# A change to a kernel

A Trainium2 kernel in Tile. Each change is traced through the code before it is run; then its result is given, and at the end why.

## The inputs

From the reference program:

~~~python
D_MODEL = 1024
BATCH = 1
SEQ = 512
DEPTH = 2
DA_HEADS = 4
DA_QK_DIM = 64
DA_V_DIM = 2 * DA_QK_DIM
DA_ROT_DIM = DA_QK_DIM // 4
ROPE_THETA = 500000.0
Q_BLOCK = 128
RET_HEADS = 4
RET_QK_DIM = 32
RET_V_DIM = 2 * RET_QK_DIM
RET_THETA = 10000.0
RET_CHUNK = 128
POOL_GROUPS = 4
POOL_DIM = 64
POOL_WINDOWS = (2, 4, 8, 16)
DA_WIDTH = DA_HEADS * DA_V_DIM
RET_WIDTH = RET_HEADS * RET_V_DIM
POOL_WIDTH = POOL_GROUPS * POOL_DIM
MIX_WIDTH = DA_WIDTH + RET_WIDTH + POOL_WIDTH
SPLIT_SIZES = (DA_HEADS * 2 * DA_QK_DIM, DA_HEADS * 2 * DA_QK_DIM, DA_WIDTH,
               RET_HEADS * RET_QK_DIM, RET_HEADS * RET_QK_DIM, RET_WIDTH, RET_WIDTH,
               POOL_WIDTH)
IN_WIDTH = 2560
D_FF = 2816
CONV_WIDTH = 3
EPS = 1e-6
HEAD_DIM = 64
N_HEADS_TOTAL = D_MODEL // HEAD_DIM
N_SB_HEADS = N_HEADS_TOTAL // 4
DIL_GROUPS = ((128, 1), (512, 4), (2048, 16))
N_DIL_GROUPS = len(DIL_GROUPS)
HEADS_PER_GROUP = (N_HEADS_TOTAL - N_SB_HEADS) // N_DIL_GROUPS
def setup_inputs(seed=0):
    out = dict(first_inputs(seed))
    for name, value in second_inputs(seed + 1).items():
        if name != "x":
            out[name + "_2"] = value
    return out
def setup_inputs(seed=0):
    import zlib
    import numpy as np
    out = dict(_drawn_inputs(seed))
    spreads = {}
    factors = {'norm_ffn1_2': 4.159, 'norm_mix_2': 3.731, 'norm_ffn2_2': 4.237}
    for name, (base, spread) in spreads.items():
        noise = np.random.default_rng([zlib.crc32(name.encode()), seed]).standard_normal(out[name].shape)
        drawn = base * np.exp(spread * noise) if base else spread * noise
        out[name] = __import__('jax').numpy.asarray(drawn.astype(out[name].dtype))
    for name, factor in factors.items():
        out[name] = (out[name] * factor).astype(out[name].dtype)
    return out
~~~

## The kernel

This version passes the check below. Parts that the changes do not touch are left out, as marked.

~~~python
import math
from contextlib import ExitStack
import ml_dtypes
import numpy as np
import concourse.bass as bass
import concourse.tile as tile
from concourse import mybir
from concourse._compat import with_exitstack
F32 = mybir.dt.float32
F32R = mybir.dt.float32r
BF = mybir.dt.bfloat16
AF = mybir.ActivationFunctionType
OP = mybir.AluOpType
AX = mybir.AxisListType.X
L = 2
D = 1024
T = 512
NT = T // 128
KD = D // 128
FF = 2816
KF = FF // 128
EPS = 1e-6
NEG = -1e30
CHUNK = 1024
MM3 = 640
STAGES = [(kind, l) for l in range(L) for kind in ("mix1", "mlp1")]
STAGES += [(kind, l) for l in range(L) for kind in ("ffn1", "mix2", "ffn2")]
MIX_ORDER = (0, 1, 4, 5, 6, 7, 2, 3)
N_CHUNKS = {"mix1": 20 + 8, "mlp1": 2 * KF + KF, "ffn1": 3 * KF, "ffn2": 3 * KF, "mix2": 40 + 4 + 8}
class Stream:
    def __init__(self, nc, raw_pool, split_pool, n_raw, n_split):
        self.nc, self.raw_pool, self.split_pool = nc, raw_pool, split_pool
        self.n_raw, self.n_split = n_raw, n_split
        self.specs, self.raw, self.parts = [], {}, {}
        self.loaded = self.split = self.taken = 0
        self.done = set()
        self.oldest = 0
    def load_ahead(self):
        while self.loaded < len(self.specs) and self.loaded - self.split < self.n_raw:
            t = self.raw_pool.tile([128, CHUNK], F32, name="wraw")
            self.nc.sync.dma_start(t, self.specs[self.loaded])
            self.raw[self.loaded] = t
            self.loaded += 1
    def split_ahead(self):
        while self.split < len(self.specs) and self.split - self.oldest < self.n_split:
            self.load_ahead()
            t = self.raw.pop(self.split)
            hi = self.split_pool.tile([128, CHUNK], F32R, name="whi")
            lo = self.split_pool.tile([128, CHUNK], F32R, name="wlo")
            self.nc.scalar.activation(hi, t, AF.Copy)
            self.nc.vector.tensor_sub(lo, t, hi.bitcast(F32))
            self.parts[self.split] = (hi, lo)
            self.split += 1
            self.load_ahead()
    def take(self):
        i = self.taken
        self.taken += 1
        self.split_ahead()
        return i, self.parts[i]
    def release(self, i):
        self.done.add(i)
        del self.parts[i]
        while self.oldest in self.done:
            self.done.remove(self.oldest)
            self.oldest += 1
        self.split_ahead()
class Background:
    def __init__(self):
        self.work, self.credit = [], 0.0
class Block:
    def __init__(self, tc, ctx, a, out):
        self.tc, self.nc, self.a, self.out = tc, tc.nc, a, out
        pool = lambda name, bufs=1, **kw: ctx.enter_context(tc.tile_pool(name=name, bufs=bufs, **kw))
        self.const = pool("const")
        self.keep = pool("keep")
        self.small = pool("small", 4)
        self.gains = pool("gains", 2)
        self.sq = pool("sq", 1)
        raw, parts = pool("wraw", 3), pool("wparts", 4)
        self.psum = pool("psum", 4, space=bass.MemoryType.PSUM)
        ctx.enter_context(tc.manual_schedule())
        self.st = Stream(self.nc, raw, parts, 3, 4)
        self.bg, self.side = Background(), Background()
        self.pending, self.clock = [], 0.0
        self.dense_tag = "a"
        self.n_half = 4
    def tick(self, ns):
        self.clock += ns
        while self.pending and self.pending[0][0] <= self.clock:
            self.pending.pop(0)[2]()
        for b in (self.bg, self.side):
            b.credit += ns
            while b.work and b.credit > 0:
                b.credit -= self.step(b)
            if not b.work:
                b.credit = min(b.credit, 0.0)
    @staticmethod
    def step(b):
        try:
            return next(b.work[0])
        except StopIteration:
            b.work.pop(0)
            return 0.0
    def until(self, ready):
        while not ready():
            for b in (self.bg, self.side):
                if b.work:
                    self.step(b)
    def drain(self):
        self.until(lambda: not self.bg.work and not self.side.work)
    def bank(self, tag, name):
        return self.psum.tile([128, 512], F32, name=name, tag=tag)
    def flip(self):
        self.dense_tag = "b" if self.dense_tag == "a" else "a"
    def split_to(self, hi, lo, src, copy_from=None):
        self.nc.scalar.activation(hi, src, AF.Copy)
        self.nc.vector.tensor_sub(lo, src, hi.bitcast(F32))
    def rstd(self, out, ss, n):
        w = ss.shape[-1]
        self.nc.gpsimd.tensor_scalar(out, ss, 1.0 / n, EPS, op0=OP.mult, op1=OP.add)
        self.nc.gpsimd.tensor_tensor(out, out, self.mhalf[:, :w], op=OP.pow)
    def load_gain(self, src):
        g = self.gains.tile([128, D], F32, name="gain")
        self.nc.sync.dma_start(g, bass.AP(tensor=src.tensor, offset=src.offset, ap=[[0, 128], [1, D]]))
        return g
    def mm3a(self, ps, w, h, first, last):
        mm = self.nc.tensor.matmul
        mm(ps, w[0], h[0], start=first, stop=False)
        mm(ps, w[0], h[1], start=False, stop=False)
        mm(ps, w[1], h[0], start=False, stop=last)
    def mm3b(self, ps, h, w, first, last):
        mm = self.nc.tensor.matmul
        mm(ps, h[0], w[0], start=first, stop=False)
        mm(ps, h[0], w[1], start=False, stop=False)
        mm(ps, h[1], w[0], start=False, stop=last)
    def square_sum(self, acc, src, scale=1.0):
        s = self.sq.tile([128, 512], BF, name="sqs")
        self.nc.scalar.activation(s, src, AF.Square, scale=scale, accum_out=acc)
    def x_ready(self, t, n, ss):
        self.square_sum(ss[:, n:n + 1], self.X[:, t, n * 512:(n + 1) * 512])
    def new_h(self):
        self.H = (self.keep.tile([128, KD, T], F32R, name="h_hi"), self.keep.tile([128, KD, T], F32R, name="h_lo"))
    def x_rstd(self, ss):
        r = self.small.tile([128, 2], F32, name="rs")
        self.nc.gpsimd.tensor_add(r[:, 0:1], ss[:, 0:1], ss[:, 1:2])
        self.rstd(r[:, 1:2], r[:, 0:1], D)
        return r[:, 1:2]
    def scaled_rows(self, t, r, gain):
        parts = []
        for n in range(2):
            xn = self.small.tile([128, 512], F32, name="xn", bufs=4)
            self.nc.vector.scalar_tensor_tensor(xn, self.X[:, t, n * 512:(n + 1) * 512], r,
                                                gain[:, n * 512:(n + 1) * 512], op0=OP.mult, op1=OP.mult)
            parts.append(xn)
        return parts
    def to_h(self, t, parts, tag):
        nc = self.nc
        for n in range(2):
            p = self.psum.tile([128, 4, 128], F32, name="ph", tag=tag)
            for j in range(4):
                nc.tensor.transpose(p[:, j, :], parts[n][:, j * 128:(j + 1) * 128], self.ident)
            hi = self.H[0][:, 4 * n:4 * n + 4, t * 128:(t + 1) * 128]
            lo = self.H[1][:, 4 * n:4 * n + 4, t * 128:(t + 1) * 128]
            self.split_to(hi, lo, p)
    def later(self, ns, t, f):
        self.pending.append((self.clock + ns, t, f))
        self.pending.sort(key=lambda x: x[0])
    def flush(self, t):
        while True:
            i = next((i for i, x in enumerate(self.pending) if x[1] <= t), None)
            if i is None:
                return
            self.pending.pop(i)[2]()
    def fm(self, evacs, halves=False):
        tag = self.dense_tag
        blocks = []
        n = self.n_half if halves else 0
        if halves and n < len(evacs):
            self.fm(evacs[:n], True)
            return self.fm(evacs[n:])
        groups = [evacs] if halves else [[e] for e in evacs]
        for group in groups:
            got = []
            for e in group:
                if not halves:
                    got.append((self.st.take(), self.bank(tag, "pa"), e))
            if halves:
                for h in range(2):
                    self.flush(2 * h + 1)
                    for j, e in enumerate(group):
                        if h == 0:
                            got.append((self.st.take(), self.bank(tag, "pa"), e))
                        (i, w), ps, _ = got[j]
                        c = slice(h * 256, (h + 1) * 256)
                        self.fm_block(ps, w, c, 256)
                        if h == 1:
                            self.st.release(i)
                            got[j][2](ps)
            else:
                for (i, w), ps, e in got:
                    self.fm_block(ps, w, slice(0, 512), 512)
                    self.st.release(i)
                    e(ps)
    def fm_block(self, ps, w, c, n):
        for k in range(KD):
            wk = [x[:, k * 128:(k + 1) * 128] for x in w]
            self.mm3a(ps[:, c], wk, [x[:, k, c] for x in self.H], k == 0, k == KD - 1)
            self.tick(MM3 * n / 512)
    def tm(self, nk, width, rows, evac, tag, tail=0):
        per = CHUNK // width
        n_chunks = nk // per
        head = max(0, n_chunks - tail)
        ps = [self.psum.tile([128, width], F32, name="pb", tag=tag) for _ in range(NT)]
        def one(w, k, t):
            j = k % per
            wk = [x[:, j * width:(j + 1) * width] for x in w]
            self.mm3b(ps[t], rows(k, t), wk, k == 0, k == nk - 1)
            self.tick(MM3 * width / 512)
        for c in range(head):
            i, w = self.st.take()
            for k in range(c * per, (c + 1) * per):
                for t in range(NT):
                    one(w, k, t)
            self.st.release(i)
        if head == n_chunks:
            for t in range(NT):
                evac(t, ps[t])
            return
        got = [self.st.take() for _ in range(head, n_chunks)]
        for t in range(NT):
            for c, (i, w) in enumerate(got):
                for k in range((head + c) * per, (head + c + 1) * per):
                    one(w, k, t)
                if t == NT - 1 and c < 1:
                    self.st.release(i)
            evac(t, ps[t])
        for i, w in got[1:]:
            self.st.release(i)
    def finish(self, nk, rows, gain, scale=None, post=None, final=False):
        nc = self.nc
        gain = self.load_gain(gain)
        post = post if post is None else self.load_gain(post)
        first, last = self.dense_tag, ("b" if self.dense_tag == "a" else "a")
        ss = [self.small.tile([128, 2], F32, name=f"ss{t}", tag="ss", bufs=8) for t in range(NT)]
        if post is not None:
            y0 = [None] * NT
            ys = [self.small.tile([128, 4], F32, name=f"ys{t}", tag="ss", bufs=8) for t in range(NT)]
        def part0(t, ps):
            if post is None:
                x = self.X[:, t, :512]
                nc.vector.scalar_tensor_tensor(x, ps, scale, x, op0=OP.mult, op1=OP.add)
                self.x_ready(t, 0, ss[t])
            else:
                y0[t] = ps
                self.square_sum(ys[t][:, 0:1], ps)
        def part1(t, ps):
            if post is None:
                x = self.X[:, t, 512:]
                nc.vector.scalar_tensor_tensor(x, ps, scale, x, op0=OP.mult, op1=OP.add)
                normed(t)
                return
            self.square_sum(ys[t][:, 1:2], ps)
            nc.gpsimd.tensor_add(ys[t][:, 2:3], ys[t][:, 0:1], ys[t][:, 1:2])
            self.rstd(ys[t][:, 3:4], ys[t][:, 2:3], D)
            def add():
                for n, src in ((0, y0[t]), (1, ps)):
                    x = self.X[:, t, n * 512:(n + 1) * 512]
                    nc.vector.scalar_tensor_tensor(src, src, ys[t][:, 3:4], post[:, n * 512:(n + 1) * 512],
                                                   op0=OP.mult, op1=OP.mult)
                    nc.vector.tensor_add(x, x, src)
                    if n == 0:
                        self.x_ready(t, 0, ss[t])
                normed(t)
            self.later(1600, t, add)
        def normed(t):
            self.x_ready(t, 1, ss[t])
            r = self.x_rstd(ss[t])
            def rows_of_h():
                parts = self.scaled_rows(t, r, gain)
                if final:
                    for n in range(2):
                        nc.sync.dma_start(self.out[0, t * 128:(t + 1) * 128, n * 512:(n + 1) * 512], parts[n])
                else:
                    self.later(1800 if t < NT - 1 else math.inf, t, lambda: self.to_h(t, parts, first))
            self.later(2300 if post is None else 4300, t, rows_of_h)
        self.tm(nk, 512, rows, part0, first)
        if not final:
            self.new_h()
        self.tm(nk, 512, rows, part1, last, tail=3 if post is None else 4)
        self.dense_tag = last
        self.n_half = 4
        if final:
            self.flush(NT)
    def begin(self, gain):
# ... lines 295 to 298 left out
        rows = {}
        def chain(t):
            ss = self.small.tile([128, 2], F32, name="ss", tag="ss", bufs=8)
            for n in range(2):
                self.x_ready(t, n, ss)
            rows[t] = self.scaled_rows(t, self.x_rstd(ss), gain)
        def turn(t):
            self.to_h(t, rows.pop(t), "b")
            if t + 2 < NT:
                chain(t + 2)
# ... lines 309 to 312 left out
    def mlp(self, conv, next_gain, final, post=None):
        nc = self.nc
        hid = (self.phase.tile([128, KF, T], F32R, name="hid_hi"), self.phase.tile([128, KF, T], F32R, name="hid_lo"))
        acts = {}
        def put(f, h):
            nc.scalar.activation(hid[0][:, f], h, AF.Copy)
            nc.vector.tensor_sub(hid[1][:, f], h, hid[0][:, f].bitcast(F32))
        def swiglu(i, ps):
            f, up = divmod(i, 2)
            if not up:
                g = self.phase.tile([128, 512], F32, name="act", bufs=3)
                nc.scalar.activation(g, ps, AF.Silu)
                acts[f] = g
            else:
                g = acts.pop(f)
                nc.vector.tensor_mul(g, g, ps)
                put(f, g)
        def conv_gelu(i, ps):
            f, val = divmod(i, 2)
            cw, cb = conv
            c = self.phase.tile([128, 512], F32, name="cv", tag="act", bufs=3)
# ... lines 334 to 347 left out
        self.flip()
        rows = lambda k, t: [x[:, k, t * 128:(t + 1) * 128] for x in hid]
        self.finish(KF, rows, next_gain, scale=0.5, post=post, final=final)
    def mlp1(self, l, next_gain, final):
        nc, a = self.nc, self.a
        cw = self.phase.tile([128, 3, 2 * KF], F32, name="cw")
        cb = self.phase.tile([128, 2 * KF], F32, name="cb")
        nc.sync.dma_start(cw, a["conv_w"][l])
        nc.sync.dma_start(cb, a["conv_b"][l])
        post = a["norm_mlp_post"][l]
        self.mlp((cw, cb), next_gain, final, post)
    def ffn(self, l, next_gain, final):
        self.mlp(None, next_gain, final)
    def scratch(self, name):
        return self.phase.tile([128, 512], F32, name=name, tag="scr", bufs=self.n_scr)
    def spare(self, name):
        return self.small.tile([128, 512], F32, name=name, tag="xn", bufs=4)
    def rope(self, out, ps, mask, cos, sin):
        nc = self.nc
        sh = self.scratch("sh")
        nc.vector.stream_shuffle(sh, ps, mask)
        nc.vector.tensor_mul(out, ps, cos)
        nc.gpsimd.tensor_mul(sh, sh, sin)
        nc.gpsimd.tensor_add(out, out, sh)
    ROPE16 = [i ^ 8 if i < 16 else i for i in range(32)]
    ROPE32 = [i ^ 16 for i in range(32)]
    def fm_parts(self, tag, bufs):
        return [self.phase.tile([128, T], F32R, name=f"{tag}_{s}", tag=tag, bufs=bufs) for s in ("hi", "lo")]
    def load_masks(self):
        self.bg_tag = "b" if self.dense_tag == "a" else "a"
        w = sum(n for _, n in BF_CONSTS)
        t = self.phase.tile([128, w], BF, name="masks")
        self.nc.gpsimd.dma_start(t, self.a["c_bf"])
        at = 0
        for name, width in BF_CONSTS:
            setattr(self, name, t[:, at:at + width])
            at += width
    def mix1(self, l, next_gain, final):
        nc, a, ph = self.nc, self.a, self.phase
        self.n_scr = 8
        lam_init = 0.8 - 0.6 * math.exp(-0.3 * l)
        load = nc.sync.dma_start
        rope_da = ph.tile([128, 2, T], F32, name="rope_da")
        load(rope_da, a["c_rope16"])
        rope_da = rope_da[:, 0], rope_da[:, 1]
        lams = self.scratch("lams")[:, :256].rearrange("p (a d) -> p a d", a=4)
        s = a["lambdas"][l]
        load(lams, bass.AP(tensor=s.tensor, offset=s.offset, ap=[[0, 128], [64, 4], [1, 64]]))
        cols = ph.tile([128, 8], F32, name="cols")
        load(cols, a["mix_cols"][l])
        pw = ph.tile([128, 2, 128], F32, name="pw")
        band = ph.tile([128, 4, 128], F32, name="band")
        bedge = ph.tile([128, 2, 4, 16], F32, name="bedge")
        rope_q, rope_k = [[self.scratch(f"rope_{s}{j}") for j in range(2)] for s in "qk"]
        def late_loads():
            load = nc.gpsimd.dma_start
            self.load_masks()
            for src, tabs in (("c_rope_rq", rope_q), ("c_rope_rk", rope_k)):
                for j in range(2):
                    load(tabs[j], a[src][:, j])
            nc.gpsimd.memset(pw, 0.0)
            for s in range(2):
                p = slice(64 * s, 64 * s + 64)
                load(pw[p, :, p], a["pool_w"][l, p])
            load(band, a["c_band"])
            load(bedge, a["c_bedge"])
        post = a["norm_mix_post"][l]
        lam = ph.tile([128, 8], F32, name="lam")
        neglam = lam[:, 5:6]
        def lambdas():
            nc.vector.tensor_mul(lams[:, 0], lams[:, 0], lams[:, 1])
            nc.vector.tensor_mul(lams[:, 2], lams[:, 2], lams[:, 3])
            nc.vector.reduce_sum(lam[:, 0:1], lams[:, 0], axis=AX)
            nc.vector.reduce_sum(lam[:, 1:2], lams[:, 2], axis=AX)
            nc.scalar.activation(lam[:, 2:4], lam[:, 0:2], AF.Exp)
            nc.vector.tensor_sub(lam[:, 4:5], lam[:, 3:4], lam[:, 2:3])
            nc.vector.tensor_scalar(lam[:, 5:6], lam[:, 4:5], -lam_init, None, op0=OP.add)
            nc.vector.tensor_scalar(cols[:, 0:1], cols[:, 0:1], 1.0 - lam_init, None, op0=OP.mult)
        fm = {}
        mix = {}
        v_da = ph.tile([128, NT, 512], F32, name="v_da")
        vg = ph.tile([128, NT, 512], F32, name="vg")
        u = ph.tile([128, NT, 256], F32, name="u")
        def to_fm(name, mask, tab):
            def evac(ps):
                fm[name] = ph.tile([128, T], F32, name="fm" + name, tag="fm", bufs=7)
                self.rope(fm[name], ps, mask, *tab)
            return evac
        def to_tm(dst):
            def evac(t, ps):
                nc.scalar.activation(dst[:, t], ps, AF.Copy)
            return evac
        h_rows = lambda k, t: [x[:, k, t * 128:(t + 1) * 128] for x in self.H]
        da = lambda n: to_fm(n, self.ROPE16, rope_da)
        dense = self.dense_tag
        self.fm([da("q0"), da("k0"), da("q1"), da("k1")], halves=True)
        late_loads()
        lambdas()
        self.tm(KD, 512, h_rows, to_tm(v_da), dense, tail=1)
        attend = lambda h: self.bg.work.append(self.diff_attention(h, fm, v_da, neglam, cols[:, 0:1], mix))
        attend((0, 1))
        self.fm([to_fm("qr", self.ROPE32, rope_q), to_fm("kr", self.ROPE32, rope_k)])
        self.tm(KD, 512, h_rows, to_tm(vg), dense, tail=1)
        self.side.work.append(self.retention(fm, vg, cols[:, 2:4], mix))
        self.fm([da("q2"), da("k2")])
        self.tm(KD, 256, h_rows, to_tm(u), dense, tail=1)
        self.side.work.append(self.pooling(u, band, bedge, pw, cols[:, 4:6], mix))
        self.fm([da("q3"), da("k3")])
        attend((2, 3))
        def rows(k, t):
            k = MIX_ORDER[k]
            self.until(lambda: k in mix)
            return [x[:, t * 128:(t + 1) * 128] for x in mix[k]]
        self.finish(KD, rows, next_gain, post=post, final=final)
    def diff_attention(self, heads, fm, v, neglam, gcol, mix):
        nc = self.nc
        units = [(h, t) for h in heads for t in range(NT)]
        raw, e, at, rec, o = {}, {}, {}, {}, {}
        def scores(h, t):
            n = 128 * (t + 1)
            q, k = fm[f"q{h}"], fm[f"k{h}"]
            if t == 0:
                rec[h] = self.small.tile([128, NT, 2], F32, name="rec", bufs=3)
            st = self.small.tile([128, 8], F32, name="st")
            es = []
            for m in range(2):
                p = slice(64 * m, 64 * m + 64)
                ps = self.bank(self.bg_tag, "psc")
                d = ps[:, n - 128:n]
                nc.tensor.matmul(d, self.ident_bf, self.causal_qk, start=True, stop=False, skip_group_check=True)
                nc.tensor.matmul(ps[:, :n], q[p, n - 128:n], k[p, :n], start=False, stop=True, skip_group_check=True)
                nc.vector.reduce_max(st[:, m:m + 1], ps[:, :n], axis=AX, negate=True)
                es.append((ps, self.scratch("e")))
            nc.vector.tensor_scalar(st[:, 2:4], st[:, 0:2], 0.125, None, op0=OP.mult)
            for m in range(2):
                ps, x = es[m]
                nc.scalar.activation(x[:, :n], ps[:, :n], AF.Exp, bias=st[:, 2 + m:3 + m], scale=0.125,
                                     accum_out=st[:, 4 + m:5 + m])
            raw[h, t] = es, st
        def weigh(h, t):
            n = 128 * (t + 1)
            es, st = raw.pop((h, t))
            r = rec[h][:, t]
            nc.vector.reciprocal(r, st[:, 4:6])
            nc.vector.scalar_tensor_tensor(st[:, 6:7], r[:, 1:2], st[:, 4:5], neglam, op0=OP.mult, op1=OP.mult)
            x0, x1 = es[0][1], es[1][1]
            nc.vector.scalar_tensor_tensor(x0[:, :n], x1[:, :n], st[:, 6:7], x0[:, :n], op0=OP.mult, op1=OP.add)
            e[h, t] = x0
        def turn(h, t):
            n = 128 * (t + 1)
            x = e.pop((h, t))
            ps = self.bank(self.bg_tag, "pat")
            for b in range(t + 1):
                nc.tensor.transpose(ps[:, b * 128:(b + 1) * 128], x[:, b * 128:(b + 1) * 128], self.ident)
            y = self.scratch("at")
            nc.scalar.activation(y[:, :n], ps[:, :n], AF.Copy)
            at[h, t] = y
        def values(h, t):
            y = at.pop((h, t))
            if t == 0:
                o[h] = self.psum.tile([128, NT, 128], F32, name="po", tag=self.bg_tag)
            for b in range(t + 1):
                nc.tensor.matmul(o[h][:, t], y[:, b * 128:(b + 1) * 128], v[:, b, h * 128:(h + 1) * 128],
                                 start=b == 0, stop=b == t)
        def norm(h):
            x = self.spare("on").rearrange("p (t d) -> p t d", t=NT)
            nc.vector.tensor_mul(x, o.pop(h), rec[h][:, :, 0:1].to_broadcast([128, NT, 128]))
            s = self.spare("osq").rearrange("p (t d) -> p t d", t=NT)
            nc.gpsimd.tensor_mul(s, x, x)
            ms = self.small.tile([128, 2, NT], F32, name="oms")
            nc.vector.reduce_sum(ms[:, 0], s, axis=AX)
            self.rstd(ms[:, 1], ms[:, 0], 128)
            nc.gpsimd.tensor_mul(x, x, ms[:, 1, :, None].to_broadcast([128, NT, 128]))
            return x
        def store(h, x):
            ps = self.bank(self.bg_tag, "pot")
            for t in range(NT):
                nc.tensor.transpose(ps[:, t * 128:(t + 1) * 128], x[:, t], self.ident)
            mix[h] = self.fm_parts("mix", 16)
            self.split_scaled(mix[h], ps, gcol)
        normed = {}
        for i in range(len(units) + 5):
            if i < len(units):
                scores(*units[i])
            if 1 <= i <= len(units):
                weigh(*units[i - 1])
                yield 1100
            if 2 <= i < len(units) + 2:
                turn(*units[i - 2])
                yield 1100
            if 3 <= i < len(units) + 3:
                h, t = units[i - 3]
                values(h, t)
                if t == NT - 1:
                    normed[h] = norm(h)
                yield 1100
            if i >= 5:
                h, t = units[i - 5]
                if t == NT - 1:
                    store(h, normed.pop(h))
    def split_scaled(self, dst, ps, col):
        nc = self.nc
        nc.scalar.activation(dst[0], ps, AF.Identity, bias=0.0, scale=col)
        nc.vector.scalar_tensor_tensor(dst[1], ps, col, dst[0].bitcast(F32), op0=OP.mult, op1=OP.subtract)
    def retention(self, fm, vg, gcols, mix):
        nc = self.nc
        mm = nc.tensor.matmul
        q, k = fm["qr"], fm["kr"]
        sg = vg[:, :, 256:]
        nc.scalar.activation(sg, sg, AF.Silu)
        kt = self.scratch("kt")
        ps = self.bank(self.bg_tag, "pkt")
        for b in range(NT):
            nc.tensor.transpose(ps[:, b * 128:(b + 1) * 128], k[:, b * 128:(b + 1) * 128], self.ident)
        nc.scalar.activation(kt, ps, AF.Copy)
        yield 1500
        sd = []
        for h in range(4):
            p = slice(32 * h, 32 * h + 32)
            ps = self.psum.tile([128, NT, 128], F32, name="prs", tag=self.bg_tag)
            for b in range(NT):
                c = slice(b * 128, (b + 1) * 128)
                mm(ps[:, b], k[p, c], q[p, c], start=True, stop=True)
            x = self.spare("sd").rearrange("p (b t) -> p b t", b=NT)
            nc.vector.tensor_mul(x, ps, self.keep_kq[:, None, :].to_broadcast([128, NT, 128]))
            sd.append(x)
            yield 1500
        state = []
        for t in range(NT - 1):
            pst = self.psum.tile([128, 4, 64], F32, name="pst", tag=self.bg_tag)
            mm(pst, kt[:, t * 128:(t + 1) * 128], vg[:, t, :256], start=True, stop=True)
            x = self.phase.tile([128, 4, 64], F32, name="state", bufs=3)
            nc.gpsimd.memset(x, 0.0)
            for h in range(4):
                p = slice(32 * h, 32 * h + 32)
# ... lines 583 to 589 left out
        for j in range(2):
            o = self.psum.tile([128, 2, 4, 64], F32, name="pr", tag=self.bg_tag)
# ... lines 592 to 599 left out
            st = self.small.tile([128, 4, 8], F32, name="rst", bufs=2)
# ... lines 601 to 615 left out
        for c in range(2):
# ... lines 617 to 623 left out
            yield 1000
    def pooling(self, u, band, bedge, pw, gcols, mix):
        nc = self.nc
        pooled = []
        for c in range(2):
            ps = self.bank(self.bg_tag, "ppl")
            for s in range(2):
                g = 2 * c + s
                p = slice(64 * s, 64 * s + 64)
                for b in range(NT):
                    src = u[:, b, g * 64:(g + 1) * 64]
                    nc.tensor.matmul(ps[p, b * 128:(b + 1) * 128], src, band[:, g],
                                     start=b == 0, stop=True, skip_group_check=True)
                for b in range(NT):
                    src = u[:, max(b - 1, 0), g * 64:(g + 1) * 64]
                    nc.tensor.matmul(ps[p, b * 128:b * 128 + 16], src, bedge[:, int(b > 0), g],
                                     start=False, stop=True, skip_group_check=True)
                yield 2000
            x = self.scratch("pl")
            nc.scalar.activation(x, ps, AF.Copy)
            pooled.append(x)
        for c in range(2):
            ps = self.bank(self.bg_tag, "ppy")
            nc.tensor.matmul(ps, pw[:, c], pooled[c], start=True, stop=True)
            parts = self.fm_parts("mix", 16)
            self.split_scaled(parts, ps, gcols[:, c:c + 1])
            mix[6 + c] = parts
            yield 2000
    def mix2(self, l, next_gain, final):
        nc, a, ph = self.nc, self.a, self.phase
        self.n_scr = 8
        load = nc.gpsimd.dma_start
        self.load_masks()
        tri = ph.tile([128, 2, 128], F32, name="tri")
        load(tri, a["c_tri"])
        self.neg_tri, self.neg_ones = tri[:, 0], tri[:, 1]
        rope = ph.tile([128, 2, T], F32, name="rope")
        load(rope, a["c_rope16"])
        nc.scalar.preload_act_table_set("natural_log_exp_and_others")
        v = ph.tile([128, NT, 6, 3, 64], F32, name="v")
        nc.gpsimd.memset(v[:, :, :, 1], 1.0)
        v_sb = ph.tile([128, NT, 256], F32, name="v_sb")
        fm = {}
        new_fm = lambda name: ph.tile([128, T], F32, name="fm" + name, tag="fm", bufs=17)
        def dil(name):
            def evac(ps):
                fm[name] = new_fm(name)
                self.rope(fm[name], ps, self.ROPE16, rope[:, 0], rope[:, 1])
            return evac
        def plain(name, scale):
            def evac(ps):
                fm[name] = new_fm(name)
                nc.scalar.activation(fm[name], ps, AF.Copy, scale=scale)
            return evac
        def v_rows(g):
            def rows(k, t):
                return [self.tokens(x[:, k], g, t) for x in self.H]
            return rows
        def to_v(g):
            def evac(t, ps):
                nc.scalar.activation(v[:, t, 2 * g:2 * g + 2, 0::2], ps.rearrange("p (a b d) -> p a b d", a=2, b=2), AF.Copy)
            return evac
        def to_vsb(t, ps):
            nc.scalar.activation(v_sb[:, t], ps, AF.Copy)
        o_dil = (ph.tile([128, 2, T], F32R, name="od_hi"), ph.tile([128, 2, T], F32R, name="od_lo"))
        o_sb = (ph.tile([128, 2, T], F32R, name="os_hi"), ph.tile([128, 2, T], F32R, name="os_lo"))
# ... lines 690 to 695 left out
        self.fm([dil(n) for n in ("q1", "q3", "q5", "k1", "k3", "k5")])
        self.bg.work.append(self.dilated(1, fm, v, o_dil))
        self.fm([plain("sq0", 0.125), plain("sq1", 0.125), plain("sk0", 1.0), plain("sk1", 1.0)])
        self.tm(KD, 256, v_rows(0), to_vsb, tag, tail=1)
# ... lines 700 to 723 left out
        rows = lambda k, t: [x[:, t * 128:(t + 1) * 128] for x in y[k]]
        self.finish(KD, rows, next_gain, scale=1.0, final=final)
    @staticmethod
    def tokens(x, g, t):
        return x[:, t::4] if g else x[:, t * 128:(t + 1) * 128]
    def dilated(self, half, fm, v, o_dil):
        nc = self.nc
        done = {}
        for s in range(2):
# ... lines 733 to 736 left out
            mx = self.small.tile([128, 3, 4], F32, name="mx", bufs=2)
# ... lines 738 to 740 left out
            ps = self.psum.tile([128, 2, 256], F32, name="pm0", tag=self.bg_tag)
# ... lines 742 to 745 left out
            ps = self.psum.tile([128, 3, 128], F32, name="pm1", tag=self.bg_tag)
# ... lines 747 to 753 left out
            for g, mask in ((1, self.causal_qk), (2, self.resid_qk)):
                ps = self.psum.tile([128, 4, 128], F32, name="pm2", tag=self.bg_tag)
# ... lines 756 to 788 left out
            for g, mask in ((1, self.causal_kq), (2, self.resid_kq)):
                def fill(g=g, mask=mask):
                    ps = self.psum.tile([128, 4, 128], F32, name="pst", tag=self.bg_tag)
                    mm(ps, self.ident_bf, mask[:, None, :].to_broadcast([128, 4, 128]), True)
                    for t in range(NT):
                        mm(ps[:, t], self.tokens(k[g], g, t), self.tokens(q[g], g, t), False)
                    x = self.scratch("es").rearrange("p (t i) -> p t i", t=4)
                    nc.vector.tensor_sub(x, ps, m.rearrange("p (i t) -> p t i", t=4))
                    nc.scalar.activation(x, x, AF.Exp, scale=0.125)
                    return [(x[:, t], t, g, None) for t in range(NT)]
# ... lines 799 to 825 left out
    def stick(self, fm, v, o_sb):
# ... lines 827 to 829 left out
        for h in range(4):
# ... lines 831 to 853 left out
            for b in range(NT):
                n = T - 128 * b
                x = self.scratch("sw")
                nc.scalar.activation(x[:, :n], z[b], AF.Exp)
                w.append(x[:, :n])
            yield 5000
            if s == 0:
                po = self.bank(self.bg_tag, "pos")
            for b in range(NT):
                mm(po[p, b * 128:], v[:, b, h * 64:(h + 1) * 64], w[b], b == 0)
            if s == 1:
                self.split_to(o_sb[0][:, c], o_sb[1][:, c], po)
            yield 1000
GAIN = {"mix1": "norm_mix_pre", "mlp1": "norm_mlp_pre", "ffn1": "norm_ffn1_2", "mix2": "norm_mix_2", "ffn2": "norm_ffn2_2"}
@with_exitstack
def body(ctx, tc, a, out, stages):
    nc = tc.nc
    B = Block(tc, ctx, a, out)
    for kind, l in stages:
        B.st.specs += [a["w_" + kind][l, i] for i in range(N_CHUNKS[kind])]
    B.ident = B.const.tile([128, 128], F32, name="ident")
    nc.sync.dma_start(B.ident, a["c_ident"])
    B.mhalf = B.const.tile([128, 8], F32, name="mhalf")
    nc.vector.memset(B.mhalf, -0.5)
    B.X = B.const.tile([128, NT, D], F32, name="X")
    gains = [a[GAIN[kind]][l] for kind, l in stages] + [a["norm_final_2"]]
    B.begin(B.load_gain(gains[0]))
    for i, (kind, l) in enumerate(stages):
        with tc.tile_pool(name=f"ph{i}", bufs=1) as B.phase:
            f = B.ffn if kind in ("ffn1", "ffn2") else getattr(B, kind)
            f(l, gains[i + 1], i == len(stages) - 1)
BF_CONSTS = [("ident_bf", 128), ("causal_qk", 128), ("resid_qk", 128), ("window_qk", 256),
             ("causal_kq", 128), ("resid_kq", 128), ("window_kq", 256), ("strict_kq", 128), ("keep_kq", 128)]
def constants():
    c = {}
    i = np.arange(128)
    c["c_ident"] = np.eye(128, dtype=np.float32)
    q, k = i[:, None], i[None, :]
    masked = lambda ok: np.where(ok, 0.0, NEG)
    causal = masked(k <= q)
    resid = masked((k <= q) & (k % 4 == q % 4))
    window = np.concatenate([masked(k >= q), causal], axis=1)
    window_t = np.concatenate([causal.T, masked(k >= q).T], axis=1)
    strict_t = masked(k < q).T
    c["c_bf"] = np.concatenate([np.eye(128), causal, resid, window, causal.T, resid.T, window_t, strict_t,
                                 (k <= q).T],
                               axis=1).astype(ml_dtypes.bfloat16)
    c["c_tri"] = np.stack([-(q >= k).astype(np.float32), -np.ones((128, 128), np.float32)], axis=1)
    def rope(head, rot, theta):
        half = rot // 2
        inv = np.float32(theta) ** (-np.arange(0, rot, 2, dtype=np.float32) / np.float32(rot))
        ang = (np.arange(T, dtype=np.float32)[None, :] * inv.astype(np.float32)[:, None]).astype(np.float32)
        cos, sin = np.cos(ang.astype(np.float64)), np.sin(ang.astype(np.float64))
        tab = np.zeros((128, 2, T))
        tab[:, 0] = 1.0
        for p in range(128):
            d = p % head
            if d < rot:
                tab[p, 0] = cos[d % half]
                tab[p, 1] = -sin[d % half] if d < half else sin[d % half]
        return tab.astype(np.float32)
    c["c_rope16"] = rope(64, 16, 500000.0)
    r = rope(32, 32, 10000.0).astype(np.float64)
    gamma = (1.0 - 2.0 ** (-5.0 - np.arange(4)))[i // 32, None, None]
    t = np.arange(T)[None, None, :]
    c["c_rope_rq"] = (r * gamma ** t).astype(np.float32)
    c["c_rope_rk"] = (r * gamma ** -t.astype(np.float64) * 32 ** -0.5).astype(np.float32)
    band = np.zeros((128, 4, 128))
    edge = np.zeros((128, 2, 4, 16))
    for g, w in enumerate((2, 4, 8, 16)):
        for t in range(128):
            band[max(0, t - w + 1):t + 1, g, t] = 1.0 / w
            band[t, g, t] -= 1.0
        for t in range(w - 1):
            edge[:t + 1, 0, g, t] = 1.0 / (t + 1) - 1.0 / w
            edge[128 + t - w + 1:, 1, g, t] = 1.0 / w
    c["c_band"], c["c_bedge"] = band.astype(np.float32), edge.astype(np.float32)
    return c
def tiles_a(w):
    n = w.shape[2] // 128
    return w.reshape(L, KD, 128, n, 128).transpose(0, 3, 2, 1, 4).reshape(L, n, 128, CHUNK)
def tiles_b(w, width):
    per = CHUNK // width
    k, n = w.shape[1] // (128 * per), w.shape[2] // width
    return w.reshape(L, k, per, 128, n, width).transpose(0, 4, 1, 3, 2, 5).reshape(L, n * k, 128, CHUNK)
def arrange(inp):
    a = {}
    for name in ("x", "norm_mix_pre", "norm_mix_post", "norm_mlp_pre", "norm_mlp_post", "norm_ffn1_2", "norm_mix_2", "norm_ffn2_2", "norm_final_2"):
        a[name] = np.ascontiguousarray(inp[name])
    a["lambdas"] = np.stack([inp["lambda_" + n] for n in ("q1", "k1", "q2", "k2")], axis=1)
    w = inp["w_in"]
    fa = tiles_a(w)
    pair = lambda h: [fa[:, h:h + 1], fa[:, 4 + h:5 + h]]
    order = pair(0) + pair(1) + [tiles_b(w[:, :, 1024:1536], 512), fa[:, 12:14], tiles_b(w[:, :, 1792:2304], 512)]
    order += pair(2) + [tiles_b(w[:, :, 2304:], 256)] + pair(3)
    w_out = inp["w_out"].reshape(L, KD, 128, D)[:, MIX_ORDER].reshape(L, D, D)
    a["w_mix1"] = np.concatenate(order + [tiles_b(w_out, 512)], axis=1)
    def pairs(g, u):
        return np.stack([tiles_a(g), tiles_a(u)], axis=2).reshape(L, 2 * KF, 128, CHUNK)
    up = inp["w_up"]
    a["w_mlp1"] = np.concatenate([pairs(up[:, :, :FF], up[:, :, FF:]), tiles_b(inp["w_down"], 512)], axis=1)
    for n in ("1", "2"):
        a["w_ffn" + n] = np.concatenate([pairs(inp[f"ffn{n}_w_gate_2"], inp[f"ffn{n}_w_up_2"]),
                                         tiles_b(inp[f"ffn{n}_w_down_2"], 512)], axis=1)
    w = inp["w_in_2"]
    fa, order = tiles_a(w), []
    take = lambda n: order.append(fa[:, n:n + 1])
    for n in (0, 2, 4, 6, 8, 10):
        take(n)
    order += [tiles_b(w[:, :, 1536 + 256 * g:1792 + 256 * g], 256) for g in range(3)]
    for n in (1, 3, 5, 7, 9, 11, 18, 19, 20, 21):
        take(n)
    order.append(tiles_b(w[:, :, 2816:3072], 256))
    for n in range(24, 40):
        take(n)
    both = np.stack([inp["w_proj_dil_2"], inp["w_proj_sb_2"]], axis=1).reshape(L, 2, 2, 128, 4, 2, 128)
    order.append(both.transpose(0, 4, 3, 5, 1, 2, 6).reshape(L, 4, 128, CHUNK))
    a["w_mix2"] = np.concatenate(order + [tiles_b(inp["w_out_2"], 512)], axis=1)
    cw = inp["conv_w"].reshape(L, 3, 2, KF, 128).transpose(0, 4, 1, 3, 2)
    a["conv_w"] = np.ascontiguousarray(cw).reshape(L, 128, 3, 2 * KF)
    cb = inp["conv_b"].reshape(L, 2, KF, 128).transpose(0, 3, 2, 1)
    a["conv_b"] = np.ascontiguousarray(cb).reshape(L, 128, 2 * KF)
    cols = np.zeros((L, 128, 8), np.float32)
    cols[:, :, 0] = inp["diff_subln"]
    cols[:, :, 2:4] = inp["ret_norm"].reshape(L, 2, 128).transpose(0, 2, 1)
# ... lines 979 to 984 left out
def kernel(**inputs):
    import concourse.bacc as bacc
    from concourse.bass_utils import run_bass_kernel_spmd
    arrays = arrange({k: np.asarray(v) for k, v in inputs.items()})
    nc = bacc.Bacc("TRN2", target_bir_lowering=False, num_devices=1)
    a = {name: nc.dram_tensor(name, x.shape, mybir.dt.from_np(x.dtype), kind="ExternalInput").ap()
         for name, x in arrays.items()}
    out = nc.dram_tensor("out", (1, T, D), F32, kind="ExternalOutput").ap()
    with tile.TileContext(nc) as tc:
        body(tc, a, out, STAGES)
    r = run_bass_kernel_spmd(nc, [arrays], core_ids=[0])
    return r.results[0]["out"]
~~~

## The check

Each version is built for the chip and then run in the instruction-level simulator with its race detector on. The run must end, and the outputs must be finite and agree with the reference within bounds. A version can fail by a data race, a semaphore race, a deadlock, NaN or inf, wrong values, a read of memory that it has not written, or a refusal by the build. The simulator fills memory that was never written with NaN and refuses most reads of bytes that still belong to an earlier tile. Tile gives a tile its slot at its first write; tiles of one tag take their slots in the order in which the code first writes them, while other ready work may be reordered; a deadlock over slots is found when the kernel is built. The race detector takes semaphore waits and drains, with what follows from them, as order. Queue order serves between TensorE's matmuls and transposes, except in the row-tile case below; on another engine it does not order a compute instruction's write after an earlier compute instruction's read, whatever the distance. It also counts as data races, when nothing orders them, two engines on one PSUM bank and 32-partition quadrant, reads included; two matmuls from different row tiles of one tiling mode into one bank and quadrant; and two Pool instructions in which different Q7 cores both read or both write the same 16 partitions, the cores being counted from each operand's start partition. A wait on an engine's compute instruction covers its earlier compute instructions. Most reads of SBUF or PSUM bytes last written under another tensor's name are refused, padding included.

## Change 1, to the kernel above

~~~diff
--- before.py
+++ after.py
@@ -25,7 +25,7 @@
 MM3 = 640
 STAGES = [(kind, l) for l in range(L) for kind in ("mix1", "mlp1")]
 STAGES += [(kind, l) for l in range(L) for kind in ("ffn1", "mix2", "ffn2")]
-MIX_ORDER = (0, 1, 4, 5, 6, 7, 2, 3)
+MIX_ORDER = (4, 5, 6, 7, 0, 1, 2, 3)
 N_CHUNKS = {"mix1": 20 + 8, "mlp1": 2 * KF + KF, "ffn1": 3 * KF, "ffn2": 3 * KF, "mix2": 40 + 4 + 8}
 class Stream:
     def __init__(self, nc, raw_pool, split_pool, n_raw, n_split):
@@ -206,7 +206,7 @@
             wk = [x[:, k * 128:(k + 1) * 128] for x in w]
             self.mm3a(ps[:, c], wk, [x[:, k, c] for x in self.H], k == 0, k == KD - 1)
             self.tick(MM3 * n / 512)
-    def tm(self, nk, width, rows, evac, tag, tail=0):
+    def tm(self, nk, width, rows, evac, tag, tail=0, opens=False):
         per = CHUNK // width
         n_chunks = nk // per
         head = max(0, n_chunks - tail)
@@ -228,6 +228,8 @@
             return
         got = [self.st.take() for _ in range(head, n_chunks)]
         for t in range(NT):
+            if opens:
+                self.flush(max(1, t))
             for c, (i, w) in enumerate(got):
                 for k in range((head + c) * per, (head + c + 1) * per):
                     one(w, k, t)
@@ -373,18 +375,21 @@
     ROPE32 = [i ^ 16 for i in range(32)]
     def fm_parts(self, tag, bufs):
         return [self.phase.tile([128, T], F32R, name=f"{tag}_{s}", tag=tag, bufs=bufs) for s in ("hi", "lo")]
-    def load_masks(self):
+    def other_tag(self):
         self.bg_tag = "b" if self.dense_tag == "a" else "a"
-        w = sum(n for _, n in BF_CONSTS)
+    def load_masks(self, n):
+        consts = BF_CONSTS[:n]
+        w = sum(n for _, n in consts)
         t = self.phase.tile([128, w], BF, name="masks")
-        self.nc.gpsimd.dma_start(t, self.a["c_bf"])
+        self.nc.gpsimd.dma_start(t, self.a["c_bf"][:, :w])
         at = 0
-        for name, width in BF_CONSTS:
+        for name, width in consts:
             setattr(self, name, t[:, at:at + width])
             at += width
     def mix1(self, l, next_gain, final):
         nc, a, ph = self.nc, self.a, self.phase
-        self.n_scr = 8
+        self.n_scr = 10
+        self.other_tag()
         lam_init = 0.8 - 0.6 * math.exp(-0.3 * l)
         load = nc.sync.dma_start
         rope_da = ph.tile([128, 2, T], F32, name="rope_da")
@@ -398,12 +403,13 @@
         pw = ph.tile([128, 2, 128], F32, name="pw")
         band = ph.tile([128, 4, 128], F32, name="band")
         bedge = ph.tile([128, 2, 4, 16], F32, name="bedge")
-        rope_q, rope_k = [[self.scratch(f"rope_{s}{j}") for j in range(2)] for s in "qk"]
+        rope_q, rope_k = [], []
         def late_loads():
             load = nc.gpsimd.dma_start
-            self.load_masks()
+            self.load_masks(3)
             for src, tabs in (("c_rope_rq", rope_q), ("c_rope_rk", rope_k)):
                 for j in range(2):
+                    tabs.append(self.spare(src[2:] + str(j)))
                     load(tabs[j], a[src][:, j])
             nc.gpsimd.memset(pw, 0.0)
             for s in range(2):
@@ -430,7 +436,7 @@
         u = ph.tile([128, NT, 256], F32, name="u")
         def to_fm(name, mask, tab):
             def evac(ps):
-                fm[name] = ph.tile([128, T], F32, name="fm" + name, tag="fm", bufs=7)
+                fm[name] = ph.tile([128, T], F32, name="fm" + name, tag="fm", bufs=6)
                 self.rope(fm[name], ps, mask, *tab)
             return evac
         def to_tm(dst):
@@ -440,29 +446,30 @@
         h_rows = lambda k, t: [x[:, k, t * 128:(t + 1) * 128] for x in self.H]
         da = lambda n: to_fm(n, self.ROPE16, rope_da)
         dense = self.dense_tag
-        self.fm([da("q0"), da("k0"), da("q1"), da("k1")], halves=True)
+        def to_vg(t, ps):
+            nc.scalar.activation(vg[:, t, :256], ps[:, :256], AF.Copy)
+            nc.scalar.activation(vg[:, t, 256:], ps[:, 256:], AF.Silu)
+        self.tm(KD, 512, h_rows, to_vg, dense, tail=4, opens=True)
         late_loads()
         lambdas()
         self.tm(KD, 512, h_rows, to_tm(v_da), dense, tail=1)
-        attend = lambda h: self.bg.work.append(self.diff_attention(h, fm, v_da, neglam, cols[:, 0:1], mix))
-        attend((0, 1))
-        self.fm([to_fm("qr", self.ROPE32, rope_q), to_fm("kr", self.ROPE32, rope_k)])
-        self.tm(KD, 512, h_rows, to_tm(vg), dense, tail=1)
+        self.fm([da("q0"), da("k0")])
+        self.bg.work.append(self.diff_attention(fm, v_da, neglam, cols[:, 0:1], mix))
+        self.fm([da("q1"), da("k1"), to_fm("qr", self.ROPE32, rope_q), to_fm("kr", self.ROPE32, rope_k)])
         self.side.work.append(self.retention(fm, vg, cols[:, 2:4], mix))
         self.fm([da("q2"), da("k2")])
         self.tm(KD, 256, h_rows, to_tm(u), dense, tail=1)
         self.side.work.append(self.pooling(u, band, bedge, pw, cols[:, 4:6], mix))
         self.fm([da("q3"), da("k3")])
-        attend((2, 3))
         def rows(k, t):
             k = MIX_ORDER[k]
             self.until(lambda: k in mix)
             return [x[:, t * 128:(t + 1) * 128] for x in mix[k]]
         self.finish(KD, rows, next_gain, post=post, final=final)
-    def diff_attention(self, heads, fm, v, neglam, gcol, mix):
+    def diff_attention(self, fm, v, neglam, gcol, mix):
         nc = self.nc
-        units = [(h, t) for h in heads for t in range(NT)]
-        raw, e, at, rec, o = {}, {}, {}, {}, {}
+        units = [(h, t) for h in range(4) for t in range(NT)]
+        raw, e, at, rec, o, oms = {}, {}, {}, {}, {}, {}
         def scores(h, t):
             n = 128 * (t + 1)
             q, k = fm[f"q{h}"], fm[f"k{h}"]
@@ -506,18 +513,20 @@
             y = at.pop((h, t))
             if t == 0:
                 o[h] = self.psum.tile([128, NT, 128], F32, name="po", tag=self.bg_tag)
+                oms[h] = self.small.tile([128, 3, NT], F32, name="oms")
             for b in range(t + 1):
                 nc.tensor.matmul(o[h][:, t], y[:, b * 128:(b + 1) * 128], v[:, b, h * 128:(h + 1) * 128],
                                  start=b == 0, stop=b == t)
+            s = self.sq.tile([128, 512], BF, name="sqs")
+            nc.scalar.activation(s[:, :128], o[h][:, t], AF.Square, scale=rec[h][:, t, 0:1],
+                                 accum_out=oms[h][:, 0, t:t + 1])
+            if t == NT - 1:
+                self.rstd(oms[h][:, 1], oms[h][:, 0], 128)
         def norm(h):
-            x = self.spare("on").rearrange("p (t d) -> p t d", t=NT)
-            nc.vector.tensor_mul(x, o.pop(h), rec[h][:, :, 0:1].to_broadcast([128, NT, 128]))
-            s = self.spare("osq").rearrange("p (t d) -> p t d", t=NT)
-            nc.gpsimd.tensor_mul(s, x, x)
-            ms = self.small.tile([128, 2, NT], F32, name="oms")
-            nc.vector.reduce_sum(ms[:, 0], s, axis=AX)
-            self.rstd(ms[:, 1], ms[:, 0], 128)
-            nc.gpsimd.tensor_mul(x, x, ms[:, 1, :, None].to_broadcast([128, NT, 128]))
+            m = oms.pop(h)
+            nc.vector.tensor_mul(m[:, 2], m[:, 1], rec[h][:, :, 0])
+            x = self.scratch("on").rearrange("p (t d) -> p t d", t=NT)
+            nc.vector.tensor_mul(x, o.pop(h), m[:, 2, :, None].to_broadcast([128, NT, 128]))
             return x
         def store(h, x):
             ps = self.bank(self.bg_tag, "pot")
@@ -528,23 +537,24 @@
         normed = {}
         for i in range(len(units) + 5):
             if i < len(units):
+                while f"k{units[i][0]}" not in fm:
+                    yield 500
                 scores(*units[i])
             if 1 <= i <= len(units):
                 weigh(*units[i - 1])
-                yield 1100
+                yield 1300
             if 2 <= i < len(units) + 2:
                 turn(*units[i - 2])
-                yield 1100
+                yield 1300
             if 3 <= i < len(units) + 3:
-                h, t = units[i - 3]
-                values(h, t)
-                if t == NT - 1:
-                    normed[h] = norm(h)
-                yield 1100
-            if i >= 5:
-                h, t = units[i - 5]
-                if t == NT - 1:
-                    store(h, normed.pop(h))
+                values(*units[i - 3])
+                yield 1300
+            if 4 <= i < len(units) + 4 and units[i - 4][1] == NT - 1:
+                h = units[i - 4][0]
+                normed[h] = norm(h)
+            if 5 <= i < len(units) + 5 and units[i - 5][1] == NT - 1:
+                h = units[i - 5][0]
+                store(h, normed.pop(h))
     def split_scaled(self, dst, ps, col):
         nc = self.nc
         nc.scalar.activation(dst[0], ps, AF.Identity, bias=0.0, scale=col)
@@ -554,7 +564,6 @@
         mm = nc.tensor.matmul
         q, k = fm["qr"], fm["kr"]
         sg = vg[:, :, 256:]
-        nc.scalar.activation(sg, sg, AF.Silu)
         kt = self.scratch("kt")
         ps = self.bank(self.bg_tag, "pkt")
         for b in range(NT):
@@ -653,7 +662,8 @@
         nc, a, ph = self.nc, self.a, self.phase
         self.n_scr = 8
         load = nc.gpsimd.dma_start
-        self.load_masks()
+        self.load_masks(len(BF_CONSTS))
+        self.other_tag()
         tri = ph.tile([128, 2, 128], F32, name="tri")
         load(tri, a["c_tri"])
         self.neg_tri, self.neg_ones = tri[:, 0], tri[:, 1]
@@ -882,8 +892,8 @@
         with tc.tile_pool(name=f"ph{i}", bufs=1) as B.phase:
             f = B.ffn if kind in ("ffn1", "ffn2") else getattr(B, kind)
             f(l, gains[i + 1], i == len(stages) - 1)
-BF_CONSTS = [("ident_bf", 128), ("causal_qk", 128), ("resid_qk", 128), ("window_qk", 256),
-             ("causal_kq", 128), ("resid_kq", 128), ("window_kq", 256), ("strict_kq", 128), ("keep_kq", 128)]
+BF_CONSTS = [("ident_bf", 128), ("causal_qk", 128), ("keep_kq", 128), ("resid_qk", 128), ("window_qk", 256),
+             ("causal_kq", 128), ("resid_kq", 128), ("window_kq", 256), ("strict_kq", 128)]
 def constants():
     c = {}
     i = np.arange(128)
@@ -895,8 +905,7 @@
     window = np.concatenate([masked(k >= q), causal], axis=1)
     window_t = np.concatenate([causal.T, masked(k >= q).T], axis=1)
     strict_t = masked(k < q).T
-    c["c_bf"] = np.concatenate([np.eye(128), causal, resid, window, causal.T, resid.T, window_t, strict_t,
-                                 (k <= q).T],
+    c["c_bf"] = np.concatenate([np.eye(128), causal, (k <= q).T, resid, window, causal.T, resid.T, window_t, strict_t],
                                axis=1).astype(ml_dtypes.bfloat16)
     c["c_tri"] = np.stack([-(q >= k).astype(np.float32), -np.ones((128, 128), np.float32)], axis=1)
     def rope(head, rot, theta):
@@ -944,8 +953,8 @@
     w = inp["w_in"]
     fa = tiles_a(w)
     pair = lambda h: [fa[:, h:h + 1], fa[:, 4 + h:5 + h]]
-    order = pair(0) + pair(1) + [tiles_b(w[:, :, 1024:1536], 512), fa[:, 12:14], tiles_b(w[:, :, 1792:2304], 512)]
-    order += pair(2) + [tiles_b(w[:, :, 2304:], 256)] + pair(3)
+    order = [tiles_b(w[:, :, 1792:2304], 512), tiles_b(w[:, :, 1024:1536], 512)]
+    order += pair(0) + pair(1) + [fa[:, 12:14]] + pair(2) + [tiles_b(w[:, :, 2304:], 256)] + pair(3)
     w_out = inp["w_out"].reshape(L, KD, 128, D)[:, MIX_ORDER].reshape(L, D, D)
     a["w_mix1"] = np.concatenate(order + [tiles_b(w_out, 512)], axis=1)
     def pairs(g, u):
~~~

### Trace

1. Hunks in order.
- `MIX_ORDER` becomes (4,5,6,7,0,1,2,3).
- `tm` gains `opens`, flushing before each t of the tail.
- `load_masks(n)` loads a prefix of `c_bf`, and `other_tag` sets `bg_tag`.
- mix1 `n_scr` goes 8→10.
- The rope tables for qr/kr move from tag "scr" to tag "xn".
- Tag "fm" goes 7→6.
- The projections are reordered: vg first, then v_da, q0/k0, q1/k1/qr/kr, q2/k2, u, q3/k3. Silu moves into `to_vg`.
- One `diff_attention` covers four heads. Its sum of squares runs on ScalarE from PSUM, `oms` has 3 rows, `on` moves to scratch, and `norm` comes one iteration later.
- mix2 calls both helpers. `BF_CONSTS`, `c_bf` and `w_mix1` are reordered.

2. Does the weight stream match the calls? The new order is columns 1792:2304 (4 chunks), 1024:1536 (4), pair 0 (2), pair 1 (2), fa[12:14] (2), pair 2 (2), 2304: (2) and pair 3 (2), which is 20 chunks. The calls take vg, v_da, q0 k0, q1 k1 qr kr, q2 k2, u, q3 k3. Each tile meets its own weights. `w_out` is indexed by the same `MIX_ORDER` that `rows` uses, so this closes.

3. Masks. The concatenation is eye, causal, (k<=q).T, resid, window, causal.T, resid.T, window_t, strict_t, and the names list follows it. The prefix of 3 is 384 columns: ident_bf, causal_qk, keep_kq. The printed mix1 code reads only those. mix2 loads all 1408.

4. The opening `tm`: nk 8, width 512, per 2, 4 chunks, tail 4, head 0. Four takes need `split - oldest < 4`, which yields chunks 0 to 3 in 4 slots of whi and wlo. Chunk 0 is released at t=3, after its last matmul is written, and only then is chunk 4 split. No circular wait.

5. Is H written before it is read? `h_rows(k, t)` reads token block t alone. `flush(max(1, t))` gives flush(1), flush(1), flush(2), flush(3), and `flush` loops until follow-ups such as `rows_of_h` and `to_h` are emitted too. Block 3's `to_h`, set at infinity, is emitted at t=3. For the first stage the scheduling lines of `begin` are left out. The earlier code relied on the same flush(1) and flush(3) for the same blocks.

6. PSUM at the seam mlp1→mix1. Tag `last` holds four part1 banks, each freed by `add(t)`. Dense bank t is first written after flush of t, so each `add` precedes the bank that may need its slot. `to_h` uses the other tag, where no background work exists yet. This closes.

7. Tag "xn" has 4 slots. `late_loads` takes all four for the tables, after flush(3) has emitted the last transposes of the scaled rows. They are held until the ropes of qr and kr. Could anything else ask for "xn" meanwhile? `norm` now uses `scratch`, and retention's `sd` begins after `self.fm([... qr, kr])` returns. The lists are filled before their evacuators unpack `*tab`. Closed.

8. Tag "fm": 10 tiles through 6 slots. One `fm` column costs 8·640 = 5120 ns. Counting from the append: scores(0,3) is issued after 1300+2600 = 3900, which ends q0 and k0. k1 exists at 10240, so iteration 4 starts there and scores(1,3) falls near 10240+3·3900 = 21940. qr arrives at 15360 and kr at 20480: six tiles made, two already finished with. q2 at 25600 and k2 at 30720 use those two. The u pass adds 10240. q3 at 46080 and k3 at 51200 find q1 and k1 free. No write precedes the reads it needs.

9. Can the wait `while f"k{...}" not in fm: yield 500` spin for ever? In `tick` each step costs 500 of credit, so it ends. `until` is only called in `finish`, after k3. q is evacuated before k, and no tick lies between `fm[name] =` and its rope. Closed.

10. Scratch slots. After scores(i): 2 for i, 2 for i-1, x0 of i-2, `at` of i-3 and possibly `on`, making 7. With pooling's two `pl` and a rope's `sh` that is 10 of 10. With retention's `kt` and `sh` it is 9; its further scratch, if any, is in left-out lines.

11. Background banks, 4. values(h+1,0) opens a second `po` while `o[h]` is held until `norm` after the yield. The two `psc` of that iteration are already finished. The first such window is iteration 7, about 24500, when retention is in its `sd` steps with one transient bank: 3. The second, iteration 11 near 45000, meets pooling with one bank. Ordinary scores need 2 + one `po` + one side bank = 4. Retention's `pr` part is partly left out, but on this count falls outside the windows.

12. New arithmetic. `e` is scaled by the sum of head half 0, so `scale=rec[h][:, t, 0:1]` squares the normalised output, and accum_out fills all 4 columns before `rstd` with width 4. `m[:,2] = m[:,1]*rec` applied to `o` gives the same product as before. Operands: ScalarE reads PSUM; the VectorE multiply has one PSUM input; Pool touches SBUF only. `sqs` is never read. The ScalarE read and the next matmul into the bank touch one tensor, so Tile orders them. The next group's `start` clears bits, not data, as the Trainium skill's PSUM page says, and finished columns keep their values.

13. Lifetimes and loop ends. rec[h] lives until iteration 4h+7, while scores(h+2,0) comes at 4h+8: 2 of 3 slots. oms: at most 2 of 4. The last `norm` is i=19 and the last `store` i=20 of range(21). All mix parts total 16 tiles in 16 slots.

14. Space in mix1: scratch +4096, fm −2048, masks 2816→768 = −2048, net 0. `oms` grows 32→64 bytes padded, times 4: +128. The printed mix1 tiles sum to about 97600 in the phase plus about 113400 persistent, about 211000 of about 212800. The other phases grow by the same 128; mix2's total cannot be formed.

15. Weighing. No printed line gives a fault. The riskiest new access is the sixth-slot reuse in "fm" by q2, closed by scores(0,3) near 3900 against 25600. Residual risk lies in retention's unseen scratch and bank use, and in 128 bytes of SBUF. The forecast is a pass.

Verdict before the run: it passes the check (chance of passing: 84 in 100).

### Result

The version passed the check.

## Why change 1 passed

A near version deadlocked:

~~~text
DeadlockException: Deadlock detected!
Tile sh_754 (needed by I-755, InstStreamShuffle from kernel.py::370) is waiting for a slot of tag 'scr' of pool 'ph0' (bufs=8); all of that tag's slots are held by at_719, e_652, e_685, e_690, rope_k0_134, rope_k1_135, rope_q0_132, rope_q1_133.
Tile wraw_833 (needed by I-834, InstDMACopy from kernel.py::41) is waiting for a slot of tag 'wraw' (without tag= or offset=, a tile's tag is its name) of pool 'wraw' (bufs=3); all of that tag's slots are held by wraw_597, wraw_704, wraw_751.
If the tiles on a line above must be live at the same time, raise bufs= for their tag or give some of them another tag.
[cut]
~~~

From that version to this one (the hunks that bear on the fault; 3 others are left out):

~~~diff
--- before.py
+++ after.py
@@ -376,16 +376,19 @@
     def fm_parts(self, tag, bufs):
         return [self.phase.tile([128, T], F32R, name=f"{tag}_{s}", tag=tag, bufs=bufs) for s in ("hi", "lo")]
-    def load_masks(self):
+    def other_tag(self):
         self.bg_tag = "b" if self.dense_tag == "a" else "a"
-        w = sum(n for _, n in BF_CONSTS)
+    def load_masks(self, n):
+        consts = BF_CONSTS[:n]
+        w = sum(n for _, n in consts)
         t = self.phase.tile([128, w], BF, name="masks")
-        self.nc.gpsimd.dma_start(t, self.a["c_bf"])
+        self.nc.gpsimd.dma_start(t, self.a["c_bf"][:, :w])
         at = 0
-        for name, width in BF_CONSTS:
+        for name, width in consts:
             setattr(self, name, t[:, at:at + width])
             at += width
     def mix1(self, l, next_gain, final):
         nc, a, ph = self.nc, self.a, self.phase
-        self.n_scr = 8
+        self.n_scr = 10
+        self.other_tag()
         lam_init = 0.8 - 0.6 * math.exp(-0.3 * l)
         load = nc.sync.dma_start
@@ -401,10 +404,11 @@
         band = ph.tile([128, 4, 128], F32, name="band")
         bedge = ph.tile([128, 2, 4, 16], F32, name="bedge")
-        rope_q, rope_k = [[self.scratch(f"rope_{s}{j}") for j in range(2)] for s in "qk"]
+        rope_q, rope_k = [], []
         def late_loads():
             load = nc.gpsimd.dma_start
-            self.load_masks()
+            self.load_masks(3)
             for src, tabs in (("c_rope_rq", rope_q), ("c_rope_rk", rope_k)):
                 for j in range(2):
+                    tabs.append(self.spare(src[2:] + str(j)))
                     load(tabs[j], a[src][:, j])
             nc.gpsimd.memset(pw, 0.0)
@@ -433,5 +437,5 @@
         def to_fm(name, mask, tab):
             def evac(ps):
-                fm[name] = ph.tile([128, T], F32, name="fm" + name, tag="fm", bufs=7)
+                fm[name] = ph.tile([128, T], F32, name="fm" + name, tag="fm", bufs=6)
                 self.rope(fm[name], ps, mask, *tab)
             return evac
@@ -522,5 +526,5 @@
             m = oms.pop(h)
             nc.vector.tensor_mul(m[:, 2], m[:, 1], rec[h][:, :, 0])
-            x = self.spare("on").rearrange("p (t d) -> p t d", t=NT)
+            x = self.scratch("on").rearrange("p (t d) -> p t d", t=NT)
             nc.vector.tensor_mul(x, o.pop(h), m[:, 2, :, None].to_broadcast([128, NT, 128]))
             return x
~~~

The easiest place to break was the scratch tag in mix1. `diff_attention` rotates e and at tiles through "scr", every `rope` takes an `sh` there, and the near version also parked four rope tables there until the ropes of qr and kr. Its message lists all 8 slots: `rope_q0_132`, `rope_q1_133`, `rope_k0_134` and `rope_k1_135`, plus `e_652`, `e_685`, `e_690` and `at_719`, while `sh_754` waits. That leaves four slots for attention and rope together. The printed order needs up to 6 for attention alone (2 e, 2 e, x0, at). The tile that could free a slot is likely behind work that needs `sh`; the cut message does not show the whole cycle.

This version takes the tables by `self.spare(...)`, tag "xn", 4 slots, and sets `self.n_scr = 10`. The tables fill "xn" exactly, after the opening `tm` has flushed the pending scaled rows. `norm` takes `self.scratch("on")`. The printed peak is then 7 for attention with `on`, plus two `pl` and one `sh`: 10 of 10. The space comes from `bufs=6` on "fm" and from `load_masks(3)`. The deciding rule, that a tile waits for a slot of its tag until one is free, comes from the message and the check's text.

The trace in hindsight. The forecast was right. Steps 7 and 10 decided it, by moving the tables to "xn" and counting 10 of 10 in "scr". Step 15 instead called the "fm" reuse the riskiest access; the near run points to "scr". One statement is false: step 9, "`until` is only called in `finish`"; `drain` also calls `self.until`, and no printed line shows its callers. The recounted times (3900, 10240, 21940, 25600, 51200), the slot counts and the 97600-byte phase sum hold. The pass settles the doubts about retention's left-out scratch and banks, the first stage's `begin` in step 5, and the 128 added bytes; those steps rested on lines not printed. It settles nothing about a chip run: not run.

To carry over. When a change starts background work earlier, count per tag the tiles that stay live until a later stage, such as preloaded tables, together with the rotating tiles of both streams. Check that the tag they are moved to has no other user until they are released.
